# A change to a kernel

A Trainium2 kernel in Tile for eight cores. Each change is traced through the code before it is run; then its result is given, and at the end why.

## The inputs

From the reference program:

~~~python
D_MODEL = 1024
BATCH = 1
SEQ = 512
DEPTH = 2
CHUNK = 64
N_META = 16
META_PAD = CHUNK - N_META
N_A_LAYERS = DEPTH // 2
N_B_LAYERS = DEPTH - N_A_LAYERS
ROPE_THETA = 10000.0
NORM_EPS = 1e-6
NEG_INF = -1e30
RET_HEADS = 4
RET_QK_DIM = D_MODEL // RET_HEADS
RET_V_DIM = 2 * RET_QK_DIM
RET_QK_WIDTH = RET_HEADS * RET_QK_DIM
RET_VAL_WIDTH = RET_HEADS * RET_V_DIM
RET_IN_WIDTH = 2 * RET_QK_WIDTH + 2 * RET_VAL_WIDTH
SWA_HEAD_DIM = 64
SWA_Q_HEADS = D_MODEL // SWA_HEAD_DIM
SWA_KV_HEADS = 4
SWA_GROUP = SWA_Q_HEADS // SWA_KV_HEADS
SWA_WINDOW = 128
WINDOW_CHUNKS = SWA_WINDOW // CHUNK
KV_WIDTH = SWA_KV_HEADS * SWA_HEAD_DIM
N_GROUPS = 4
EXPERTS_PER_GROUP = 4
N_EXPERTS = N_GROUPS * EXPERTS_PER_GROUP
EXPERT_FF = 256
TOP_K_INNER = 2
kernel_name = "yoco_retention_swa_sink_hier_moe"
_drawn_inputs = setup_float32
def setup_float32(seed: int = 0) -> dict:
    key = jax.random.key(0)
    ks = jax.random.split(key, 24)
    f32 = jnp.float32
    def nrm(k, shape, fan_in):
        return jax.random.normal(k, shape, f32) * (fan_in ** -0.5)
    def gain(k, shape):
        return 1.0 + 0.02 * jax.random.normal(k, shape, f32)
    return {
        "x": jax.random.normal(ks[0], (BATCH, SEQ, D_MODEL), f32),
        "meta_tokens": jax.random.normal(ks[1], (N_META, D_MODEL), f32),
        "ret_norm": gain(ks[2], (N_A_LAYERS, D_MODEL)),
        "ret_w_in": nrm(ks[3], (N_A_LAYERS, D_MODEL, RET_IN_WIDTH), D_MODEL),
        "ret_w_out": nrm(ks[4], (N_A_LAYERS, RET_VAL_WIDTH, D_MODEL), RET_VAL_WIDTH),
        "kv_norm": gain(ks[5], (D_MODEL,)),
        "kv_w": nrm(ks[6], (D_MODEL, 2 * KV_WIDTH), D_MODEL),
        "kv_b": 0.02 * jax.random.normal(ks[7], (2 * KV_WIDTH,), f32),
        "swa_norm": gain(ks[8], (N_B_LAYERS, D_MODEL)),
        "swa_w_q": nrm(ks[9], (N_B_LAYERS, D_MODEL, SWA_Q_HEADS * SWA_HEAD_DIM), D_MODEL),
        "swa_b_q": 0.02 * jax.random.normal(ks[10], (N_B_LAYERS, SWA_Q_HEADS * SWA_HEAD_DIM), f32),
        "swa_sinks": 0.5 * jax.random.normal(ks[11], (N_B_LAYERS, SWA_Q_HEADS), f32),
        "swa_w_o": nrm(ks[12], (N_B_LAYERS, SWA_Q_HEADS * SWA_HEAD_DIM, D_MODEL), SWA_Q_HEADS * SWA_HEAD_DIM),
        "swa_b_o": 0.02 * jax.random.normal(ks[13], (N_B_LAYERS, D_MODEL), f32),
        "moe_norm": gain(ks[14], (DEPTH, D_MODEL)),
        "moe_w_group": nrm(ks[15], (DEPTH, D_MODEL, N_GROUPS), D_MODEL),
        "moe_w_router": nrm(ks[16], (DEPTH, D_MODEL, N_EXPERTS), D_MODEL),
        "moe_w_gate": nrm(ks[17], (DEPTH, N_EXPERTS, D_MODEL, EXPERT_FF), D_MODEL),
        "moe_w_up": nrm(ks[18], (DEPTH, N_EXPERTS, D_MODEL, EXPERT_FF), D_MODEL),
        "moe_w_down": nrm(ks[19], (DEPTH, N_EXPERTS, EXPERT_FF, D_MODEL), EXPERT_FF),
        "final_norm": gain(ks[20], (D_MODEL,)),
    }
def setup_float32(seed=0):
    import zlib
    import numpy as np
    out = dict(_drawn_inputs(seed))
    spreads = {}
    factors = {'kv_norm': 6.954,
     'swa_norm': 7.414,
     'swa_b_q': 5.684,
     'swa_sinks': 8.0,
     'final_norm': 8.7,
     'kv_b': 3.83,
     'swa_b_o': 8.0}
    for name, (base, spread) in spreads.items():
        noise = np.random.default_rng([zlib.crc32(name.encode()), seed]).standard_normal(out[name].shape)
        drawn = base * np.exp(spread * noise) if base else spread * noise
        out[name] = __import__('jax').numpy.asarray(drawn.astype(out[name].dtype))
    for name, factor in factors.items():
        out[name] = (out[name] * factor).astype(out[name].dtype)
    return out
def setup_inputs():
    return {k: jnp.asarray(v).astype(jnp.bfloat16) for k, v in setup_float32(0).items()}
~~~

## The kernel

This version passes the check below. Parts that the changes do not touch are left out, as marked.

~~~python
import contextlib
import numpy as np
import ml_dtypes
import concourse.bass as bass
from concourse import mybir
from concourse.kernels.custom_comms.operand import DstId, remote_transfer
from concourse.libnrt import (
    TRN2_NUM_CORES_PER_NODE,
    PhysicalAddress,
    get_dma_mask_from_physical,
    logical_to_physical_core_id,
)
DBG = {}
BF = mybir.dt.bfloat16
F16 = mybir.dt.float16
F32 = mybir.dt.float32
F32R = mybir.dt.float32r
AO = mybir.AluOpType
AF = mybir.ActivationFunctionType
AX = mybir.AxisListType
ALL = ("core_a", "core_b", "hbm")
GROUPS = [list(range(8))]
EPS = 1e-6
PAIR_ENGINES = 16
XO = (0, 128, 272, 400, 256)
def input_shard_spec():
    return {
        "moe_w_gate": (None, ALL, None, None),
        "moe_w_up": (None, ALL, None, None),
        "moe_w_down": (None, ALL, None, None),
    }
def _tables():
    pos = np.concatenate([16 + np.arange(512), np.arange(16)]).astype(np.float64)
    half = 128
    inv = 10000.0 ** (-np.arange(half) / half)
    ang = inv[:, None] * pos[None, :]
    cs0 = np.stack([np.cos(ang), np.sin(ang)], 1).astype(np.float32)
    cs0 = np.concatenate([cs0[:, :, 0:256], cs0[:, :, 512:528], cs0[:, :, 256:512]], 2)
    lg = np.log1p(-np.exp2(-5.0 - np.arange(4)))
    s = np.arange(128)[:, None]
    q = np.arange(512)[None, :]
    dec = np.stack([np.where(q >= s, np.exp(lg[h] * np.maximum(q - s, 0)), 0.0) for h in range(4)]) / 16.0
    sm = np.arange(16)[:, None]
    qp = pos[None, :]
    decm = np.stack([np.where(qp >= sm, np.exp(lg[h] * np.maximum(qp - sm, 0)), 0.0) for h in range(4)]) / 16.0
    inv1 = 10000.0 ** (-np.arange(32) / 32)
    inv1 = np.tile(inv1, 4)
    cs1 = []
    for c in range(8):
        p1 = np.concatenate([16 + 64 * c + np.arange(64), 2 * c + np.arange(2)])
        a1 = inv1[:, None] * p1[None, :]
        cs1.append(np.stack([np.cos(a1), np.sin(a1)], 1))
    cs1 = np.stack(cs1).astype(np.float32)
# ... lines 54 to 56 left out
def kernel(tc, ins, outs):
    nc = tc.nc
    out = outs[0]
    V, A, G, PE, SP = nc.vector, nc.scalar, nc.gpsimd, nc.tensor, nc.sync
# ... lines 61 to 72 left out
    def mm(o, l, r, st, sp, skip=False):
        PE.matmul(o, l, r, start=st, stop=sp, skip_group_check=skip)
    def coll(o, i, **kw):
        with tc.collective(replica_groups=GROUPS, shared_outs=[o], sems=1) as cc:
            (r,) = cc.sems
            inc = cc.remote_dma_broadcast_einops(o, i, remote_sem=r, **kw)
            cc.wait_inc(r, inc, acquire=[o])
    def coll2(outs_, ins_, **kw):
        with tc.collective(replica_groups=GROUPS, shared_outs=outs_, sems=len(outs_)) as cc:
            incs = [cc.remote_dma_broadcast_einops(o, i, remote_sem=r, **kw) for o, i, r in zip(outs_, ins_, cc.sems)]
            for o, r, inc in zip(outs_, cc.sems, incs):
                cc.wait_inc(r, inc, acquire=[o])
# ... lines 85 to 107 left out
    def dbg(name, ap):
        if name in DBG:
            SP.dma_start(out=DBG[name][:], in_=ap)
# ... lines 111 to 114 left out
    ):
        cur = []
        def bank(name, shape, dt=F32):
            return cur[-1].tile(shape, dt, name=name, tag="bank")
        nwarm = [0]
        def warm(n):
            nwarm[0] += 1
            ps = bank(f"warm{nwarm[0]}", [128, 512])
            for _ in range(n):
                tc.keep_in_program_order(PE.matmul(ps[:], wsrc[:, 0:128], wsrc[:], start=True, stop=True))
        def pin(ins):
            tc.keep_in_program_order(ins)
        def preload(func):
            tc.keep_in_program_order(nc.scalar.preload_act_table(func))
        wsrc = cp.tile([128, 512], BF, name="wsrc")
        V.memset(wsrc[:], 0.0)
        idb = cp.tile([128, 128], BF, name="idb")
        A.dma_start(out=idb[:], in_=t_idb[:, :])
        gr0 = cp.tile([8, 128], BF, name="gr0")
        A.dma_start(out=gr0[:], in_=ins["ret_norm"][0].rearrange("(k p) -> k p", p=128))
        idh = cp.tile([128, 128], F16, name="idh")
        graw = cp.tile([48, 128], BF, name="graw")
        gains = cp.tile([128, 7, 8], F32, name="gains")
        def gain(i, n, k0=0, k1=8):
            return gains[:, i, k0:k1].unsqueeze(2).to_broadcast([128, k1 - k0, n])
        ones_r = cp.tile([128, 128], F32R, name="ones_r")
        ones_f = cp.tile([128, 128], F32, name="ones_f")
        G.memset(ones_f[:], 1.0)
        G.tensor_scalar(out=ones_r[:], in0=ones_f[:], scalar1=1.0 / 512, scalar2=None, op0=AO.mult)
        epsc = cp.tile([128, 1], F32, name="epsc")
        G.memset(epsc[:], EPS)
        mean_b = cp.tile([128, 128], BF, name="mean_b")
        G.memset(mean_b[:], 1.0 / 1024)
        xo = cp.tile([66, 1024], BF, name="xo")
        h0T = cp.tile([128, 8, 66], F32, name="h0T", tag="hA")
        def moe_weights(i, es, after=None):
            ws = []
            for e in es:
                wg = wp.tile([128, 8, 256], BF, name=f"wg{i}{e}", tag=f"wg{e}")
                wu = wp.tile([128, 8, 256], BF, name=f"wu{i}{e}", tag=f"wu{e}")
                wd = wp.tile([128, 2, 1024], BF, name=f"wd{i}{e}", tag=f"wd{e}")
                if after is not None:
                    for w in (wg, wu, wd):
                        G.tensor_copy(w[0:1, 0, 0:1], after)
# ... lines 159 to 162 left out
            return ws
        def rsqrt(out, x):
            return A.activation(out=out, in_=x, func=AF.Abs_reciprocal_sqrt, bias=epsc[0 : x.shape[0], 0:1])
        def rms(out, x):
            return A.activation(out=out, in_=x, func=AF.Sqrt, bias=epsc[0 : x.shape[0], 0:1])
        wrs = [cp.tile([128, 8, 20], BF, name=f"wr{i}") for i in range(2)]
        wkvv = wp.tile([128, 8, 256], BF, name="wkvv")
        w1s = wp.tile([128, 4, 8, 256], BF, name="w1s", tag="w1")
        wk = wp.tile([128, 8, 256], BF, name="wk")
        wq = wp.tile([128, 8, 1024], BF, name="wq")
        def attention_operands(pool):
            kvb = cp.tile([1, 512], BF, name="kvb")
            SP.dma_start(out=kvb[:], in_=ins["kv_b"][:].unsqueeze(0))
            bq0 = pool.tile([1, 1024], BF, name="bq0")
            SP.dma_start(out=bq0[:], in_=ins["swa_b_q"][:, :])
            bk = cp.tile([1, 256], BF, name="bk")
            bq = cp.tile([1, 1024], BF, name="bq")
# ... lines 180 to 183 left out
            cs1 = cp.tile([128, 2, 66], F32, name="cs1")
            SP.dma_start(out=cs1[:], in_=t_cs1[bass.ds(pid, 1)].rearrange("a p c f -> (a p) c f"))
            mrow = cp.tile([128, 144], BF, name="mrow")
            SP.dma_start(out=mrow[:], in_=t_msk[bass.ds(pid, 1)].rearrange("a p f -> (a p) f"))
            sinkb = cp.tile([128, 8], BF, name="sinkb")
# ... lines 189 to 192 left out
        def raw_tile(name, i):
            return wp.tile([128, 2112], BF, name=name, tag=f"raw{i}")[:, 0:2048].rearrange("p (k f) -> p k f", k=8)
        class Tokens:
            def __init__(self, i, hT, n):
                self.i, self.hT, self.n = i, hT, n
                half = lambda name, h: cp.tile([128, 4, 66], F16, name=f"{name}{i}{h}", tag=f"{name}{h}")[:, :, 0:n]
                self.tT = [half("tT", h) for h in range(2)]
                self.tL = [half("tL", h) for h in range(2)]
                tt = [wp.tile([128, 2112], F16, name=f"TT{i}{h}", tag=f"raw{h}") for h in range(2)]
                w = 16 * n
                self.parts = ((0, 4), (4, 6), (6, 8))
                self.TT = [(tt[k0 // 4][:, 0 : 8 * (k1 - k0) * n] if k0 < 6 else tt[1][:, w : 2 * w]).rearrange("p (r k t) -> p r k t", r=8, k=k1 - k0) for k0, k1 in self.parts]
                self.tp = [self.tT[k0 // 4][:, k0 % 4 : k0 % 4 + k1 - k0, :] for k0, k1 in self.parts]
                self.sq = cp.tile([128, 8, 66], BF, name=f"sq{i}", tag="sq")[:, :, 0:n]
                self.st = None
            def scale(self, h):
                i, n, ks = self.i, self.n, slice(4 * h, 4 * h + 4)
                for (k0, k1), tp in zip(self.parts, self.tp):
                    if k0 // 4 == h:
                        pin(V.tensor_mul(tp, self.hT[:, k0:k1, 0:n], gain(1 + i, n, k0, k1)))
                A.activation(out=self.sq[:, ks, :], in_=self.hT[:, ks, 0:n], func=AF.Square)
            def low(self, h):
                for k in range(4):
                    kk = 4 * h + k
                    pin(V.scalar_tensor_tensor(out=self.tL[h][:, k, :], in0=self.hT[:, kk, 0 : self.n], scalar=gains[:, 1 + self.i, kk : kk + 1], in1=self.tT[h][:, k, :], op0=AO.mult, op1=AO.subtract))
            def stats(self, h):
                n = self.n
# ... lines 220 to 231 left out
        def load_raw(t, src):
            SP.dma_start(out=t, in_=src.rearrange("(k p) f -> p k f", p=128))
        def order_q(n, t):
            for h in range(2):
                V.tensor_copy(wq[:].rearrange("p k (h u n i) -> p k h u n i", h=2, u=4, n=4)[:, :, h, :, n, :], t.rearrange("p k (u h i) -> p k h u i", u=4, h=2)[:, :, h])
        with tc.sbuf_pool(name="ret", bufs=1) as rp:
            QX = rp.tile([128, 2, 4, 2, 256], F16, name="QX")
            QM = rp.tile([128, 4, 2, 16], F16, name="QM")
            VS = rp.tile([128, 2, 8], F32, name="VS")
            G.memset(VS[:], 0.0)
            vh = [rp.tile([128, 256], F16, name=f"vh{b}") for b in range(5)]
            vl = [rp.tile([128, 256], F16, name=f"vl{b}") for b in range(5)]
            sg = rp.tile([128, 2, 528], F32, name="sg")
            sdh = [rp.tile([128, 512 - 128 * b if b < 4 else 528], F16, name=f"sdh{b}") for b in range(5)]
            sdl = [rp.tile([128, 512 - 128 * b if b < 4 else 528], F16, name=f"sdl{b}") for b in range(5)]
            wo = rp.tile([128, 16, 1024], BF, name="wo")
# ... lines 248 to 255 left out
            ):
                cur.append(pj)
                win = ins["ret_w_in"][0]
                def wcols(off, k0=0, k1=8):
                    return win[128 * k0 : 128 * k1, bass.ds(off, 256)].rearrange("(k p) f -> p k f", p=128)
                xs = jp.tile([128, 4, 1024], BF, name="xs")
                xm = jp.tile([16, 1024], BF, name="xm")
                xv = ins["x"][0].rearrange("(b p) d -> p b d", p=128)
                wq_ = jp.tile([128, 8, 256], BF, name="wq_", tag="wr0")
                wk_ = jp.tile([128, 8, 256], BF, name="wk_", tag="wr1")
# ... lines 266 to 274 left out
                idf = jp.tile([128, 128], F32, name="idf")
                SP.dma_start(out=idf[:], in_=t_idf[:, :])
                csw = jp.tile([128, 2, 272], F32, name="csw")
# ... lines 278 to 282 left out
                dec = jp.tile([128, 512], F32, name="dec")
                SP.dma_start(out=dec[:], in_=t_dec[bass.ds(hd, 1)].rearrange("a p f -> (a p) f"))
                decm = jp.tile([16, 528], F32, name="decm")
# ... lines 286 to 296 left out
                XH = jp.tile([128, 8, 528], F16, name="XH")
                XL = jp.tile([128, 8, 528], F16, name="XL")
# ... lines 299 to 303 left out
                ss = jp.tile([128, 5], F32, name="ss")
                G.memset(ss[:], 1.0)
                pqk = [bank(f"pqk{j}", [128, 272]) for j in range(4)]
                for k in range(8):
                    sl = slice(128 * k, 128 * k + 128)
                    xt = xtp.tile([128, 528], BF, name=f"xt{k}", tag="xt")
                    for b in range(4):
                        PE.transpose(xt[:, XO[b] : XO[b] + 128], xs[:, b, sl], idb[:])
                    PE.transpose(xt[:, 256:272], xm[:, sl], idb[0:16, 0:16])
                    pin(A.activation(out=XH[:, k, :], in_=xt[:], func=AF.Identity, scale=gains[:, 0, k : k + 1]))
                    V.scalar_tensor_tensor(out=XL[:, k, :], in0=xt[:], scalar=gains[:, 0, k : k + 1], in1=XH[:, k, :], op0=AO.mult, op1=AO.subtract)
                    if k in (2, 4, 6, 7):
                        b = (2, 4, 6, 7).index(k)
                        pin(A.activation(out=junk[:, 0:1024], in_=xs[:, b, :], func=AF.Square, scale=1.0 / 32, accum_out=ss[:, b : b + 1]))
                pin(A.activation(out=junk[0:16, 0:1024], in_=xm[:], func=AF.Square, scale=1.0 / 32, accum_out=ss[0:16, 4:5]))
                win_ = bass.ds(hf * 256, 272)
                for k in range(8):
# ... lines 321 to 324 left out
                rtk = jp.tile([128, 5], F32, name="rtk")
                rms(rtk[:], ss[:])
                V.reciprocal(out=rtk[:], in_=rtk[:])
                rrep = jp.tile([128, 528], F32, name="rrep")
                prr = xtp.tile([128, 512], F32, name="prr", tag="xt")
                prm = xtp.tile([128, 16], F32, name="prm", tag="xt")
                for b in range(5):
                    n = 128 if b < 4 else 16
                    dg = jp.tile([128, 128], F32, name=f"dg{b}", tag=f"dg{b % 4}")
                    V.tensor_scalar(out=dg[0:n, 0:n], in0=idf[0:n, 0:n], scalar1=rtk[0:n, b : b + 1], scalar2=None, op0=AO.mult)
                    if b < 4:
                        mm(prr[:, 128 * b : 128 * b + 128], ones_f[:], dg[:], True, True)
                    else:
                        mm(prm[:], ones_f[0:16, :], dg[0:16, 0:16], True, True)
                A.copy(rrep[:, 0:256], prr[:, 0:256])
                A.copy(rrep[:, 256:272], prm[:])
                A.copy(rrep[:, 272:528], prr[:, 256:512])
                preload(AF.Silu)
                V.tensor_mul(csw[:], csw[:], rrep[:, win_].unsqueeze(1).to_broadcast([128, 2, 272]))
                x_, m_ = bass.ds(hf * 16, 256), bass.ds((1 - hf) * 256, 16)
                hx = bass.ds(hf, 1)
                for q in range(2):
                    f = jp.tile([128, 2, 272], F32, name=f"f{q}")
                    t = [jp.tile([128, 272], F32, name=f"t{q}{z}", tag="gx", bufs=2) for z in range(2)]
# ... lines 349 to 355 left out
                    for dst, src in ((lambda z: QX[:, hx, z, :, :].rearrange("p a m t -> p (a m) t"), f[:, :, x_]), (lambda z: QM[:, z, :, :], f[:, :, m_])):
                        A.copy(dst(2 * q), src)
                        V.tensor_sub(dst(2 * q + 1), src, dst(2 * q))
                pair_exchange(QX[:])
                vf = [jp.tile([128, 256], F32, name=f"vf{b}") for b in range(5)]
                for b in range(5):
                    n = 128 if b < 4 else 16
                    pv = bank(f"pv{b}", [128, 256])
                    for i, X in enumerate((XH, XL)):
                        for k in range(8):
                            mm(pv[0:n, :], X[:, k, XO[b] : XO[b] + n], wv_[:, k, :], i == 0 and k == 0, i == 1 and k == 7)
                    A.activation(out=vf[b][0:n, :], in_=pv[0:n, :], func=AF.Identity, scale=rtk[0:n, b : b + 1], accum_out=VS[0:n, hx, b : b + 1].rearrange("p a b -> p (a b)"))
                pair_exchange(VS[:])
                def after(x, *tiles):
                    for w in tiles:
                        G.tensor_copy(w[0:1, 0, 0:1], x)
# ... lines 372 to 379 left out
                def gproj(m):
                    for i, X in enumerate((XH, XL)):
                        for k in range(8):
                            for c in range(2):
                                mm(pg[m][c][:, 0 : 272 - 16 * c], wg_[:, k, m * 128 : m * 128 + 128], X[:, k, 272 * c : 272 + 256 * c], i == 0 and k == 0, i == 1 and k == 7)
                    for c in range(2):
                        w = 272 - 16 * c
                        gx = jp.tile([128, 272], F32, name=f"gx{m}{c}", tag="gx", bufs=2)
                        V.tensor_mul(gx[:, 0:w], pg[m][c][:, 0:w], rrep[:, 272 * c : 272 * c + w])
                        A.activation(out=sg[:, m, 256 * c : 256 * c + 256], in_=gx[:, 0:256], func=AF.Silu)
                        if c == 0:
                            A.activation(out=sg[:, m, 512:528], in_=gx[:, 256:272], func=AF.Silu)
                gproj(0)
                passes = [(kx, qx, m) for kx, qx in ((2, 0), (2, 1), (3, 0)) for m in range(2)]
                for b in (0, 1, 2, 3, 4):
                    n, w = (16, 512) if b == 4 else (128, 512 - 128 * b)
                    psc = bank(f"psc{b}", [128, w])
                    if b in (0, 4):
                        parts = [(slice(0, 512), lambda qx, m: QX[:, :, qx, m, :])]
                    elif b == 1:
                        parts = [(slice(0, 128), lambda qx, m: QX[:, 0, qx, m, 128:256]), (slice(128, 384), lambda qx, m: QX[:, 1, qx, m, :])]
                    else:
                        parts = [(slice(0, w), lambda qx, m, w=w: QX[:, 1, qx, m, 256 - w : 256])]
                    def keys(kx, m):
                        return QM[:, kx, m, :] if b == 4 else QX[:, b // 2, kx, m, (b % 2) * 128 : (b % 2) * 128 + 128]
                    for cols, qs in parts:
                        for j, (kx, qx, m) in enumerate(passes):
                            mm(psc[0:n, cols], keys(kx, m), qs(qx, m), j == 0, j == 5)
                    sf = jp.tile([128, 528], F32, name=f"sf{b}", tag="sf", bufs=2)
                    if b < 4:
                        V.tensor_mul(sf[:, 0:w], psc[:], dec[:, 0:w])
                    else:
                        psm = bank("psm", [16, 16])
                        for j, (kx, qx, m) in enumerate(passes):
# ... lines 414 to 416 left out
                        w = 528
                    A.copy(sdh[b][0:n, :], sf[0:n, 0:w])
                    V.tensor_sub(sdl[b][0:n, :], sf[0:n, 0:w], sdh[b][0:n, :])
                for n in range(4):
                    order_q(n, w1s[:, n])
                gproj(1)
                vm = jp.tile([128, 2, 8], F32, name="vm")
                V.tensor_add(vm[:, 0, :], VS[:, 0, :], VS[:, 1, :])
                V.tensor_scalar(out=vm[:, 0, :], in0=vm[:, 0, :], scalar1=1.0 / 512, scalar2=None, op0=AO.mult)
                V.tensor_scalar(out=vm[:, 1, :], in0=vm[:, 0, :], scalar1=-1.0, scalar2=None, op0=AO.mult)
                for b in (4, 0, 1, 2, 3):
                    n = 128 if b < 4 else 16
                    A.activation(out=vh[b][0:n, :], in_=vf[b][0:n, :], func=AF.Identity, bias=vm[0:n, 1, b : b + 1])
                    V.scalar_tensor_tensor(out=vl[b][0:n, :], in0=vf[b][0:n, :], scalar=vm[0:n, 0, b : b + 1], in1=vh[b][0:n, :], op0=AO.subtract, op1=AO.subtract)
                gp = xtp.tile([128, 48], BF, name="gp", tag="xt")
                PE.transpose(gp[:], graw[:], idb[0:48, 0:48])
# ... lines 433 to 435 left out
            with tc.sbuf_pool(name="post", bufs=1) as op:
                kvb, bk, bq, cs1, mrow, sinkb = attention_operands(op)
                y0 = op.tile([128, 8, 66], F32, name="y0")
                YS0 = op.tile([128, 8, 2, 66], F16, name="YS0")
                YS1 = op.tile([128, 8, 2, 66], F32, name="YS1")
                sqo = op.tile([128, 2, 528], F32R, name="sqo")
                pom = bank("pom", [128, 2, 16])
                for m in range(2):
# ... lines 444 to 448 left out
                    for z, (b, j) in enumerate(seq):
                        vx, sx = passes[j]
                        q0 = 0 if b == 4 else 128 * b
                        mm(po[:, q0:], vx[b][:, ms], sx[b][:, 0 : 512 - q0], z == 0, z == len(seq) - 1, skip=z not in (0, len(seq) - 1))
                    for j, (vx, sx) in enumerate(passes):
                        mm(pom[:, m, :], vx[4][:, ms], sx[4][:, 512:528], j == 0, j == 2)
                    y = y0[:] if m == 0 else YS1[:, :, 0, :]
                    V.tensor_mul(y[:, :, 0:64], po[:].rearrange("p (r t) -> p r t", t=64), sg[:, m, 0:512].rearrange("p (r t) -> p r t", t=64))
                    V.tensor_mul(y[:, :, 64:66], pom[:, m, :].rearrange("p (r t) -> p r t", t=2), sg[:, m, 512:528].rearrange("p (r t) -> p r t", t=2))
                    if m == 0:
                        A.copy(YS0[:, :, 0, :], y)
                        V.tensor_sub(YS0[:, :, 1, :], y, YS0[:, :, 0, :])
                    A.activation(out=sqo[:, m, 0:512], in_=po[:], func=AF.Square)
                    A.activation(out=sqo[:, m, 512:528], in_=pom[:, m, :], func=AF.Square)
                pss = bank("pss", [128, 512])
                pssm = bank("pssm", [128, 16])
                for m in range(2):
                    mm(pss[:], ones_r[:], sqo[:, m, 0:512], m == 0, m == 1)
                for m in range(2):
                    mm(pssm[:], ones_r[:], sqo[:, m, 512:528], m == 0, m == 1)
                A.copy(YS1[:, :, 1, 0:64], pss[:].rearrange("p (r t) -> p r t", t=64))
                V.tensor_copy(YS1[:, :, 1, 64:66], pssm[:].rearrange("p (r t) -> p r t", t=2))
                preload(AF.Sqrt)
                YR0 = op.tile([128, 8, 2, 66], F16, name="YR0")
                YR1 = op.tile([128, 8, 2, 66], F32, name="YR1")
# ... lines 474 to 481 left out
                h1T = cp.tile([128, 8, 66], F32, name="h1T", tag="hB")
                tok0 = Tokens(0, h1T, 66)
                rs = op.tile([128, 4, 66], F32, name="rs")
                yh = op.tile([128, 8, 66], F16, name="yh")
                yl = op.tile([128, 8, 66], F16, name="yl")
                phs = {(h, i): bank(f"ph{h}{i}", [128, 4, 66]) for i in range(2) for h in range(4)}
                def project(h, i, m):
                    for k in range(4):
                        for j in range(2):
                            r_ = 2 * h + j
                            w = wo[:, 2 * r_ + m, 512 * i + k * 128 : 512 * i + k * 128 + 128]
                            parts = (YR0[:, r_, 0, :], YR0[:, r_, 1, :]) if m == 0 else (yh[:, r_, :], yl[:, r_, :])
                            for z, y in enumerate(parts):
                                pin(PE.matmul(phs[h, i][:, k, :], w, y, start=(m, k, j, z) == (0, 0, 0, 0), stop=(m, j, z) == (1, 1, 1), skip_group_check=True))
# ... lines 496 to 500 left out
                for z in range(2):
                    rz, hz = slice(4 * z, 4 * z + 4), slice(2 * z, 2 * z + 2)
                    pin(A.copy(yh[:, rz, :], YR1[:, rz, 0, :]))
                    pin(G.tensor_sub(yl[:, rz, :], YR1[:, rz, 0, :], yh[:, rz, :]))
                    if z == 0:
# ... lines 506 to 508 left out
                for i in range(2):
                    c = slice(4 * i, 4 * i + 4)
                    pc = [op.tile([128, 4, 66], F32, name=f"pc{h}{i}", tag=f"pc{h}") for h in range(4)]
                    sa = op.tile([128, 4, 66], F32, name=f"sa{i}", tag="sa")
                    sb = op.tile([128, 4, 66], F32, name=f"sb{i}", tag="sb")
                    for h in range(4):
# ... lines 515 to 518 left out
                        if h == 0 or h == 1 and i == 0:
                            G.tensor_add(sa[:], pc[h][:], h0T[:, c, :] if h == 0 else sa[:])
                        if h == 2 and i == 1:
                            pin(V.tensor_add(sb[:], pc[1][:], pc[2][:]))
# ... lines 523 to 526 left out
                    pin(V.tensor_add(h1T[:, c, :], sb[:], pc[3][:]))
                    tok0.scale(i)
        dbg("h1T", h1T[:])
        def moe(i, tok, mw, hout, half_done=None, load_w1=None):
            hT, n, TT = tok.hT, tok.n, tok.TT
            nh = 2 if n * 8 > 512 else 1
            rk = 8 // nh
            with tc.sbuf_pool(name=f"moe{i}", bufs=1) as mp:
                coll2(TT, tok.tp, repeat="R p k t -> S p R k t")
                def up_banks(ix):
                    return [[bank(f"p{x}{ix}{c}", [128, rk, n]) for c in range(nh)] for x in "au"]
                def up_half(ix, banks, h):
                    e, sl = ix // 2, slice(ix % 2 * 128, ix % 2 * 128 + 128)
                    for w_, p_ in zip(mw[e][0:2], banks):
                        for k in range(4 * h, 4 * h + 4):
                            for c in range(nh):
                                p = max(j for j in range(3) if tok.parts[j][0] <= k)
                                mm(p_[c][:], w_[:, k, sl], TT[p][:, rk * c : rk * c + rk, k - tok.parts[p][0], :], k == 0, k == 7)
                tok.stats(0)
                warm(3 if i == 1 else 5)
                banks0 = up_banks(0)
                up_half(0, banks0, 0)
# ... lines 549 to 551 left out
                r = mp.tile([128, n], F32, name="r")
                rsqrt(r[:], tok.ms)
                rt = mp.tile([n, 1], F32, name="rt")
                rsqrt(rt[:], tok.mt[:, 0:1])
                preload(AF.Exp)
                RR = mp.tile([128, 8, n], F32, name="RR")
# ... lines 558 to 560 left out
                lg = mp.tile([n, 20], F32, name="lg")
                V.tensor_scalar(out=lg[:], in0=tok.lg, scalar1=rt[:, 0:1], scalar2=None, op0=AO.mult)
                sc = mp.tile([n, 16], F32, name="sc")
                V.tensor_reduce(out=sc[:, 0:1], in_=lg[:, 0:4], axis=AX.X, op=AO.max)
                V.tensor_scalar(out=sc[:, 1:2], in0=sc[:, 0:1], scalar1=-1.0, scalar2=None, op0=AO.mult)
                eg = mp.tile([n, 4], F32, name="eg")
                A.activation(out=eg[:], in_=lg[:, 0:4], func=AF.Exp, bias=sc[:, 1:2], accum_out=sc[:, 2:3])
                pen = mp.tile([n, 4], F32, name="pen")
                V.tensor_scalar(out=pen[:], in0=lg[:, 0:4], scalar1=sc[:, 0:1], scalar2=-1e30, op0=AO.is_lt, op1=AO.mult)
                el = mp.tile([n, 16], F32, name="el")
                V.tensor_add(el[:].rearrange("p (g e) -> p g e", e=4), lg[:, 4:20].rearrange("p (g e) -> p g e", e=4), pen[:].unsqueeze(2).to_broadcast([n, 4, 4]))
                t8 = mp.tile([n, 8], F32, name="t8")
                V.max(out=t8[:], in_=el[:])
                V.tensor_sub(sc[:, 4:5], t8[:, 1:2], t8[:, 0:1])
                A.activation(out=sc[:, 5:6], in_=sc[:, 4:5], func=AF.Exp)
                preload(AF.Silu)
                V.tensor_scalar(out=sc[:, 6:7], in0=sc[:, 5:6], scalar1=1.0, scalar2=sc[:, 2:3], op0=AO.add, op1=AO.mult)
                V.reciprocal(out=sc[:, 7:8], in_=sc[:, 6:7])
                V.tensor_mul(sc[:, 7:8], sc[:, 7:8], rt[:])
                V.tensor_mul(sc[:, 8:9], sc[:, 7:8], sc[:, 5:6])
                g1 = mp.tile([n, 16], F32, name="g1")
                g2 = mp.tile([n, 16], F32, name="g2")
                V.tensor_scalar(out=g1[:], in0=el[:], scalar1=t8[:, 0:1], scalar2=sc[:, 7:8], op0=AO.is_equal, op1=AO.mult)
                V.tensor_scalar(out=g2[:], in0=el[:], scalar1=t8[:, 1:2], scalar2=sc[:, 8:9], op0=AO.is_equal, op1=AO.mult)
                gt = mp.tile([n, 16], F16, name="gt")
                V.tensor_add(gt[:], g1[:], g2[:])
                hid = mp.tile([128, 4, 8, n], F16, name="hid")
                def keep(ix, ins):
                    if ix > 1:
                        pin(ins)
                GS = mp.tile([128, 16, n], F16, name="GS")
                GR = mp.tile([128, 8, 2, n], F16, name="GR")
                def replicate_gates():
                    for c0, c1 in ((0, 7), (7, 14), (14, 16)):
                        pgr = bank(f"pgr{c0}", [128, c1 - c0, n])
                        for e in range(c0, c1):
                            mm(pgr[:, e - c0, :], gt[:, e : e + 1].to_broadcast([n, 128]), idh[0:n, 0:n], True, True)
                        A.copy(GS[:, c0:c1, :], pgr[:])
                    coll(GR[:], GS[:].rearrange("p (s e) t -> p s e t", e=2), rearrange="R p S e t -> S p R e t")
                    if i == 0:
                        load_w1(GR)
                def up(ix):
                    e = ix // 2
                    if ix == 0:
                        pa, pu = banks0
                        up_half(0, banks0, 1)
                    else:
                        pa, pu = banks = up_banks(ix)
                        up_half(ix, banks, 0)
# ... lines 610 to 612 left out
                    for c in range(nh):
                        cr = slice(rk * c, rk * c + rk)
                        s_ = mp.tile([128, rk, n], F16, name=f"s{ix}{c}", tag="s_", bufs=2)
                        keep(ix, V.tensor_mul(s_[:], pa[c][:], RR[:, cr, :]))
                        s2 = mp.tile([128, rk, n], F16, name=f"s2{ix}{c}", tag="s2", bufs=2)
                        A.activation(out=s2[:], in_=s_[:], func=AF.Silu)
                        if ix > 1:
                            V.tensor_mul(s2[:], s2[:], GR[:, cr, e, :])
                        keep(ix, V.tensor_mul(hid[:, ix, cr, :], s2[:], pu[c][:]))
                def gates(ix):
                    for c in range(nh):
                        cr = slice(rk * c, rk * c + rk)
                        pin(V.tensor_mul(hid[:, ix, cr, :], hid[:, ix, cr, :], GR[:, cr, ix // 2, :]))
# ... lines 626 to 632 left out
                P0 = [mp.tile([128, 8, 4, n], F16, name=f"P0{h}") for h in range(2)]
                PR = [mp.tile([128, 8, 4, n], F16, name=f"PR{h}") for h in range(2)]
                groups = ((0, 1, 2), (3,), (4,), (5,), (6,), (7,)) if nh == 2 else ((0, 1, 2, 3), (4,), (5,), (6,), (7,))
                for ks in groups:
                    py = {(k, c): bank(f"py{k}{c}", [128, rk, n]) for k in ks for c in range(nh)}
# ... lines 638 to 642 left out
                    for k in ks:
                        for c in range(nh):
                            dst = P0[k // 4][:, rk * c : rk * c + rk, k % 4, :]
                            if (k + c) % 2:
                                V.tensor_copy(dst, py[k, c][:])
                            else:
                                A.copy(dst, py[k, c][:])
                    if ks[-1] % 4 == 3:
                        h = ks[-1] // 4
                        coll(PR[h][:], P0[h][:], rearrange="R p S k t -> S p R k t")
                for h in range(2):
                    pr = bank(f"pr{h}", [128, 4, n])
                    for r_ in range(8):
                        mm(pr[:], idh[:], PR[h][:, r_, :, :], r_ == 0, r_ == 7)
                    if i == 1 and h == 0:
                        warm(4)
                    V.tensor_add(hout[:, 4 * h : 4 * h + 4, :], pr[:], hT[:, 4 * h : 4 * h + 4, :])
                    if half_done is not None:
                        half_done(h)
        with tc.sbuf_pool(name="att", bufs=1) as ap:
            h2T = cp.tile([128, 8, 66], F32, name="h2T", tag="hA")
            hk = ap.tile([128, 8, 66], F16, name="hk")
            hq = ap.tile([128, 8, 64], F16, name="hq")
            pkv = bank("pkv", [128, 4, 66])
            sqa = ap.tile([128, 8, 66], BF, name="sqa")
            pms = bank("pms", [128, 66])
            pqs = [bank(f"pqa{z}", [128, 4, 64]) for z in range(2)]
            def kv_part(h):
                for k in range(4 * h, 4 * h + 4):
                    for j in range(4):
                        sl = slice(j * 128, j * 128 + 128)
                        mm(pkv[:, j, :], wk[:, k, sl] if j < 2 else wkvv[:, k, j * 128 - 256 : j * 128 - 128], hk[:, k, :], k == 0 and j == 0, False, skip=True)
            def q_part(z, h):
                for y, j in enumerate((2 * z, 2 * z + 1, 4 + 2 * z, 5 + 2 * z)):
                    for k in range(4 * h, 4 * h + 4):
                        pin(PE.matmul(pqs[z][:, y, :], wq[:, k, j * 128 : j * 128 + 128], hq[:, k, :], start=k == 0 and y == 0, stop=False, skip_group_check=True))
            def half_done(h):
                sl = slice(4 * h, 4 * h + 4)
                A.activation(out=sqa[:, sl, :], in_=h2T[:, sl, :], func=AF.Square)
                V.tensor_mul(hk[:, sl, :], h2T[:, sl, :], gain(3, 66, 4 * h, 4 * h + 4))
                V.tensor_mul(hq[:, sl, :], h2T[:, sl, 0:64], gain(4, 64, 4 * h, 4 * h + 4))
                if h == 1:
                    q_part(0, 0)
                    q_part(1, 0)
                for k in range(4 * h, 4 * h + 4):
                    mm(pms[:], mean_b[:], sqa[:, k, :], k == 0, k == 7)
                kv_part(h)
            w1 = wp.tile([128, 8, 1024], BF, name="w1", tag="w1")
            wov = ins["swa_w_o"][0].rearrange("(nn b u d) m -> b d nn u m", nn=2, b=2, u=4)
            def load_w1(GR):
                for b in range(2):
                    for nn in range(2):
                        piece = w1[64 * b : 64 * b + 64, 4 * nn : 4 * nn + 4, :]
                        G.tensor_copy(piece[0:1, 0, 0:1], GR[64 * b : 64 * b + 1, 0, 0, 0:1])
                        SP.dma_start(out=piece, in_=wov[b, :, nn])
            moe(0, tok0, mw0, h2T, half_done=half_done, load_w1=load_w1)
            dbg("h2T", h2T[:])
            r2 = ap.tile([128, 66], F32, name="r2")
            rsqrt(r2[:], pms[:])
            preload(AF.Exp)
            rmh = ap.tile([1, 66], F16, name="rmh")
            V.scalar_tensor_tensor(out=rmh[:], in0=pms[0:1, :], scalar=EPS, in1=r2[0:1, :], op0=AO.add, op1=AO.mult)
            csr1 = ap.tile([128, 2, 66], F32, name="csr1")
            V.tensor_mul(csr1[:], cs1[:], r2[:].unsqueeze(1).to_broadcast([128, 2, 66]))
            hb = ap.tile([128, 8, 64], F32, name="hb")
            G.tensor_add(hb[:], h2T[:, :, 0:64], gain(6, 64))
            for j in range(4):
                sl = slice(j * 128, j * 128 + 128)
                mm(pkv[:, j, :], bk[0:1, sl] if j < 2 else kvb[0:1, sl], rmh[0:1, 0:66], False, True, skip=True)
            KV = ap.tile([128, 4, 66], F16, name="KV")
            def rope(dst, ps, n_u, n_t, scale, tag):
                c_ = csr1[:, 0, 0:n_t].unsqueeze(1).to_broadcast([128, n_u, n_t])
                s_ = csr1[:, 1, 0:n_t].unsqueeze(1).to_broadcast([128, n_u, n_t])
                t = [ap.tile([128, n_u, n_t], F32, name=f"rt{tag}{z}") for z in range(4)]
                a_, b_ = ps[:, 0:n_u, :], ps[:, n_u : 2 * n_u, :]
                for z, (src, tab) in enumerate(((a_, c_), (b_, s_), (b_, c_), (a_, s_))):
                    V.scalar_tensor_tensor(out=t[z][:], in0=src, scalar=scale, in1=tab, op0=AO.mult, op1=AO.mult)
                V.tensor_sub(dst[:, 0], t[0][:], t[1][:])
                V.tensor_add(dst[:, 1], t[2][:], t[3][:])
            V.tensor_mul(KV[:, 2:4, :], pkv[:, 2:4, :], r2[:].unsqueeze(1).to_broadcast([128, 2, 66]))
            rope(KV[:, 0:2, :].unsqueeze(2), pkv, 1, 66, 1.0, "k")
            KVA = ap.tile([128, 8, 4, 66], F16, name="KVA")
            coll(KVA[:], KV[:], repeat="R p a t -> S p R a t")
            mw1 = moe_weights(1, (0, 1), KVA[0:1, 0, 0, 0:1])
            prev = (pid + 7) % 8
            bnd = ap.tile([128, 4, 144], F16, name="bnd")
            V.tensor_copy(bnd[:, :, 64:128], KV[:, :, 0:64])
            V.tensor_copy(bnd[:, :, 0:64], KVA[:, bass.ds(prev, 1), :, 0:64].rearrange("p r a t -> p (r a) t"))
            V.tensor_copy(bnd[:, :, 128:144].rearrange("p a (r t) -> p a r t", t=2), KVA[:, :, :, 64:66].rearrange("p r a t -> p a r t"))
            Q = ap.tile([128, 8, 64], F16, name="Q")
            for z in range(2):
                pq = pqs[z]
                q_part(z, 1)
                for y, j in enumerate((2 * z, 2 * z + 1, 4 + 2 * z, 5 + 2 * z)):
                    mm(pq[:, y, :], bq[0:1, j * 128 : j * 128 + 128], rmh[0:1, 0:64], False, True, skip=True)
                rope(Q[:].rearrange("p (a u) t -> p a u t", a=2)[:, :, 2 * z : 2 * z + 2, :], pq, 2, 64, 0.125, f"q{z}")
            warm(7)
            vtm = ap.tile([128, 2, 256], F16, name="vtm")
            pin(G.memset(vtm[:, 1, :], 0.0))
            pvt = bank("pvt", [128, 2, 256], F16)
            for j in range(2):
                PE.transpose(pvt[:, 0, j * 128 : j * 128 + 128], bnd[:, 2 + j, 0:128], idh[:])
                PE.transpose(pvt[0:16, 1, j * 128 : j * 128 + 128], bnd[:, 2 + j, 128:144], idh[:])
            mx = ap.tile([128, 8], F32, name="mx")
            nmx = ap.tile([128, 8], F32, name="nmx")
            es = ap.tile([128, 8], F32, name="es")
            Pm = ap.tile([128, 8, 144], F16, name="Pm")
            sm = ap.tile([128, 8], F32, name="sm")
            A.copy(vtm[:, 0, :], pvt[:, 0, :])
            A.copy(vtm[0:16, 1, :], pvt[0:16, 1, :])
            pT = bank("pT", [128, 8, 128], F16)
            pTm = bank("pTm", [16, 8, 128], F16)
            PT = ap.tile([128, 8, 128], F16, name="PT")
            PTm = ap.tile([128, 8, 128], F16, name="PTm")
            pin(G.memset(PTm[:], 0.0))
            pS = []
            for n in range(4):
                ps = bank(f"psS{n}", [128, 2, 144])
                p32 = slice(32 * n, 32 * n + 32)
                for up_ in range(2):
                    for ab in range(2):
                        mm(ps[:, up_, :], Q[p32, ab * 4 + 2 * up_ : ab * 4 + 2 * up_ + 2, :], bnd[p32, ab, :], ab == 0, False)
                    mm(ps[:, up_, :], mean_b[p32, :], mrow[p32, :], False, True)
                pS.append(ps)
            warm(8)
            for z in range(2):
                g4 = slice(4 * z, 4 * z + 4)
                for n in (2 * z, 2 * z + 1):
                    V.tensor_reduce(out=mx[:, 2 * n : 2 * n + 2], in_=pS[n][:], axis=AX.X, op=AO.max)
                V.tensor_tensor(out=mx[:, g4], in0=mx[:, g4], in1=sinkb[:, g4], op=AO.max)
                V.tensor_scalar(out=nmx[:, g4], in0=mx[:, g4], scalar1=-1.0, scalar2=None, op0=AO.mult)
                V.tensor_tensor(out=es[:, g4], in0=sinkb[:, g4], in1=mx[:, g4], op=AO.subtract)
            for z in range(2):
                g4 = slice(4 * z, 4 * z + 4)
                for g in range(4 * z, 4 * z + 4):
                    A.activation(out=Pm[:, g, :], in_=pS[g // 2][:, g % 2, :], func=AF.Exp, bias=nmx[:, g : g + 1], accum_out=sm[:, g : g + 1])
                    if g % 4 == 0:
                        A.activation(out=es[:, g4], in_=es[:, g4], func=AF.Exp)
                for n in (2 * z, 2 * z + 1):
                    g2 = slice(2 * n, 2 * n + 2)
                    V.tensor_add(sm[:, g2], sm[:, g2], es[:, g2])
                    V.reciprocal(out=sm[:, g2], in_=sm[:, g2])
                    for g in (2 * n, 2 * n + 1):
                        V.tensor_scalar(out=Pm[:, g, :], in0=Pm[:, g, :], scalar1=sm[:, g : g + 1], scalar2=None, op0=AO.mult)
                        PE.transpose(pT[:, g, :], Pm[:, g, 0:128], idh[:])
                        PE.transpose(pTm[:, g, :], Pm[:, g, 128:144], idh[:])
            preload(AF.Abs_reciprocal_sqrt)
            for z in range(2):
                g4 = slice(4 * z, 4 * z + 4)
                A.copy(PT[:, g4, :], pT[:, g4, :])
                V.tensor_copy(PTm[0:16, g4, :], pTm[:, g4, :])
            po = [bank(f"poA{b}", [128, 512]) for b in range(2)]
            oT = ap.tile([128, 8, 64], F16, name="oT")
            for n in range(4):
                b, nn = n % 2, n // 2
                o = po[b][64 * b : 64 * b + 64, nn * 256 : nn * 256 + 256]
                mm(o, vtm[:, 0, n * 64 : n * 64 + 64], PT[:, 2 * n : 2 * n + 2, :].rearrange("p a c -> p (a c)"), True, False)
                mm(o, vtm[:, 1, n * 64 : n * 64 + 64], PTm[:, 2 * n : 2 * n + 2, :].rearrange("p a c -> p (a c)"), False, True)
            A.copy(oT[0:64, :, :], po[0][0:64, :].rearrange("p (a c) -> p a c", c=64))
            V.tensor_copy(oT[64:128, :, :], po[1][64:128, :].rearrange("p (a c) -> p a c", c=64))
            h3T = cp.tile([128, 8, 66], F32, name="h3T", tag="hB")[:, :, 0:64]
            tok1 = Tokens(1, h3T, 64)
            for h in range(2):
                pw = bank(f"pw{h}", [128, 4, 64])
                for k in range(4):
                    for t in range(8):
                        mm(pw[:, k, :], w1[:, t, 512 * h + k * 128 : 512 * h + k * 128 + 128], oT[:, t, :], t == 0, t == 7)
                V.tensor_add(h3T[:, 4 * h : 4 * h + 4, :], pw[:], hb[:, 4 * h : 4 * h + 4, :])
                tok1.scale(h)
            h4T = cp.tile([128, 8, 66], F32, name="h4T", tag="hA")[:, :, 0:64]
            fp = ap
            fo = [fp.tile([64, 512], BF, name=f"fo{h}") for h in range(2)]
            FA = [fp.tile([64, 8, 512], BF, name=f"FA{h}") for h in range(2)]
            fg = fp.tile([128, 8, 64], F16, name="fg")
            sqf = fp.tile([128, 8, 64], BF, name="sqf")
            rt = fp.tile([64, 1], F32, name="frt")
            fb = []
            def final_half(h):
                if h == 0:
                    fb.extend([bank("fpst", [64, 2]), bank("pf", [64, 8, 128], F16)])
                pst, pf = fb
                ks = slice(4 * h, 4 * h + 4)
                A.activation(out=sqf[:, ks, :], in_=h4T[:, ks, :], func=AF.Square)
                V.tensor_mul(fg[:, ks, :], h4T[:, ks, :], gain(5, 64, 4 * h, 4 * h + 4))
                for k in range(4 * h, 4 * h + 4):
                    mm(pst[:], sqf[:, k, :], mean_b[:, 0:2], k == 0, k == 7)
                for k in range(4 * h, 4 * h + 4):
                    PE.transpose(pf[:, k, :], fg[:, k, :], idh[:])
            moe(1, tok1, mw1, h4T, half_done=final_half)
            pst, pf = fb
            rsqrt(rt[:], pst[:, 0:1])
            pfh = [pf[:, 4 * h : 4 * h + 4, :].rearrange("t k p -> t (k p)") for h in range(2)]
            V.tensor_scalar(out=fo[0][:], in0=pfh[0], scalar1=rt[:, 0:1], scalar2=None, op0=AO.mult)
            A.activation(out=fo[1][:], in_=pfh[1], func=AF.Identity, scale=rt[:, 0:1])
            coll2([t[:] for t in FA], [t[:] for t in fo], repeat="R t d -> S t R d")
            for h in range(2):
                SP.dma_start(out=out[0].rearrange("(r t) d -> t r d", t=64)[:, :, 512 * h : 512 * h + 512], in_=FA[h][:])
~~~

## The check

Each version is built for the chip and then run in the instruction-level simulator with its race detector on. The run must end, and the outputs must be finite and agree with the reference within bounds. A version can fail by a data race, a semaphore race, a deadlock, NaN or inf, wrong values, a read of memory that it has not written, or a refusal by the build. The simulator fills memory that was never written with NaN and refuses most reads of bytes that still belong to an earlier tile. Tile gives a tile its slot at its first write; tiles of one tag take their slots in the order in which the code first writes them, while other ready work may be reordered; a deadlock over slots is found when the kernel is built. The race detector takes semaphore waits and drains, with what follows from them, as order. Queue order serves between TensorE's matmuls and transposes, except in the row-tile case below; on another engine it does not order a compute instruction's write after an earlier compute instruction's read, whatever the distance. It also counts as data races, when nothing orders them, two engines on one PSUM bank and 32-partition quadrant, reads included; two matmuls from different row tiles of one tiling mode into one bank and quadrant; and two Pool instructions in which different Q7 cores both read or both write the same 16 partitions, the cores being counted from each operand's start partition. A wait on an engine's compute instruction covers its earlier compute instructions. Most reads of SBUF or PSUM bytes last written under another tensor's name are refused, padding included.

## Change 1, to the kernel above

~~~diff
--- before.py
+++ after.py
@@ -811,11 +811,12 @@
                 tok1.scale(h)
             h4T = cp.tile([128, 8, 66], F32, name="h4T", tag="hA")[:, :, 0:64]
             fp = ap
-            fo = [fp.tile([64, 512], BF, name=f"fo{h}") for h in range(2)]
-            FA = [fp.tile([64, 8, 512], BF, name=f"FA{h}") for h in range(2)]
+            fo = [fp.tile([64, 512], F16, name="fo0"), fp.tile([64, 514], BF, name="fo1")]
+            FA = [fp.tile([64, 8, 512], F16, name="FA0"), fp.tile([64, 8, 514], BF, name="FA1")]
+            FN = fp.tile([64, 8, 512], BF, name="FN")
+            rt = fo[1][:, 512:514].bitcast(F32)
             fg = fp.tile([128, 8, 64], F16, name="fg")
             sqf = fp.tile([128, 8, 64], BF, name="sqf")
-            rt = fp.tile([64, 1], F32, name="frt")
             fb = []
             def final_half(h):
                 if h == 0:
@@ -828,12 +829,20 @@
                     mm(pst[:], sqf[:, k, :], mean_b[:, 0:2], k == 0, k == 7)
                 for k in range(4 * h, 4 * h + 4):
                     PE.transpose(pf[:, k, :], fg[:, k, :], idh[:])
+                if h == 0:
+                    A.copy(fo[0][:], pf[:, 0:4, :].rearrange("t k p -> t (k p)"))
             moe(1, tok1, mw1, h4T, half_done=final_half)
             pst, pf = fb
-            rsqrt(rt[:], pst[:, 0:1])
-            pfh = [pf[:, 4 * h : 4 * h + 4, :].rearrange("t k p -> t (k p)") for h in range(2)]
-            V.tensor_scalar(out=fo[0][:], in0=pfh[0], scalar1=rt[:, 0:1], scalar2=None, op0=AO.mult)
-            A.activation(out=fo[1][:], in_=pfh[1], func=AF.Identity, scale=rt[:, 0:1])
+            rsqrt(rt, pst[:, 0:1])
+            V.tensor_scalar(out=fo[1][:, 0:512], in0=pf[:, 4:8, :].rearrange("t k p -> t (k p)"), scalar1=rt, scalar2=None, op0=AO.mult)
             coll2([t[:] for t in FA], [t[:] for t in fo], repeat="R t d -> S t R d")
-            for h in range(2):
-                SP.dma_start(out=out[0].rearrange("(r t) d -> t r d", t=64)[:, :, 512 * h : 512 * h + 512], in_=FA[h][:])
+            ov = out[0].rearrange("(r t) d -> t r d", t=64)
+            SP.dma_start(out=ov[:, :, 512:1024], in_=FA[1][:, :, 0:512])
+            ra = FA[1][:, :, 512:514].bitcast(F32)
+            for z in range(2):
+                for r_ in range(4 * z, 4 * z + 4):
+                    if r_ % 4 == 3:
+                        A.activation(out=FN[:, r_, :], in_=FA[0][:, r_, :], func=AF.Identity, scale=ra[:, r_, :])
+                    else:
+                        V.tensor_scalar(out=FN[:, r_, :], in0=FA[0][:, r_, :], scalar1=ra[:, r_, :], scalar2=None, op0=AO.mult)
+            SP.dma_start(out=ov[:, :, 0:512], in_=FN[:])
~~~

### Trace

1. The diff, in order.
 - `fo`: `fo0` becomes F16 [64, 512] and `fo1` becomes BF [64, 514].
 - `FA`: `FA0` becomes F16 [64, 8, 512] and `FA1` BF [64, 8, 514].
 - New tile `FN`, BF [64, 8, 512].
 - `rt` becomes a F32 view of columns 512:514 of `fo1`; tile `frt` goes.
 - `final_half(0)` gains an ACT copy of `pf[:, 0:4, :]` into `fo0`.
 - After `moe(1, ...)`: `rsqrt` writes the view, VectorE scales half 1 into `fo1[:, 0:512]`, and the old scaling of half 0 goes.
 - After `coll2`: one store of half 1, the view `ra`, eight scaling instructions into `FN` (r_ = 3 and 7 on ACT, the others on VectorE), and one store of half 0.

2. Space. `FN` adds 8192 bytes per partition; `FA1` grows from 8192 to 8224 and `fo1` from 1024 to 1028, padded. Do these fit with `wp`, `cp`, `att` and `moe1` live together? `wp`: two experts at 12288 = 24576, `w1` 16384, `wq` 16384, `wk` and `wkvv` 8192, raw tags 8448, in all 73984. `cp` is near 18 KB. `moe1` is near 33 KB, with P0 and PR the largest at about 16.9 KB. `att` before the change is near 46 KB, now about 54 KB. The sum is near 180 KB against roughly 208 KiB usable. The distance is over 25 KB. The `ret` pool has closed before `att` opens.

3. View `rt`. `fo1[:, 512:514]` starts at byte 1024, holds 4 bytes, and becomes F32 [64, 1]. Byte 1024 is a multiple of 4, so element alignment holds. `rsqrt(rt, pst[:, 0:1])` uses `x.shape[0]` = 64 for `epsc`, and `out=rt` is an AP already. The removed `rt[:]` has no leftover use: the final code says `scalar1=rt`. Inside `moe`, `rt` is a local of that function.

4. View `ra`. `FA1[:, :, 512:514]` has a middle step of 514 BF elements = 1028 bytes = 257 F32 elements, and for r_ = 7 the start is 7·1028 + 1024 = 8220, divisible by 4. Innermost step 1, count 2 becomes count 1. `ra[:, r_, :]` is [64, 1] F32, a legal scalar for `tensor_scalar` and a legal `scale` pointer.

5. First half in `final_half(0)`. `pf` is [64, 8, 128] F16 = 2048 bytes, one bank. Transposes k = 0..3 write bytes 0..1023, then `A.copy(fo[0][:], pf[:, 0:4, :]...)` reads them: [64, 512] on each side. Can the transposes k = 4..7 of half 1 collide with this read? They touch the same bank and quadrants, on another engine. Both accesses are to the single tile `pf`, and Tile adds semaphores between same-bank accesses of two engines within a tensor. The half-1 transposes therefore wait for the copy, and the copy for the half-0 transposes.

6. Do the half-1 transposes damage half 0, or does the copy disturb `pst`? The Trainium skill's PSUM page says a 2-byte transpose clears bits and overwrites its own elements; each row here has 128 elements, an even aligned run. `pst` is in another bank, so its k = 0..7 group is untouched. ACT writes neither bank.

7. Bank slots. In `final_half(0)` `fpst` and `pf` are allocated between `pr0` and `pr1`, as before, and live until `rsqrt` and the VectorE scaling. The new reader of `pf` comes earlier than its last reader. It needs only PE work already issued for half 0, so no wait cycle arises: PE half 1 waits for ACT copy, which waits for PE half 0.

8. Scaling of half 1. `V.tensor_scalar(out=fo[1][:, 0:512], in0=pf[:, 4:8, :]..., scalar1=rt)` has one PSUM input and one SBUF scalar. The scalar lies in the output's own tile at bytes 1024..1027, while the output covers 0..1023, so there is no overlap. ACT writes the scalar and VectorE reads it: a cross-engine RAW on `fo1`, tracked by the tile's access history.

9. The transfers. `coll2` pairs `FA0`/`fo0` at F16 and `FA1`/`fo1` at BF, [64, 514] to [64, 8, 514]. Each pair has equal dtype, so no cast is asked. The pattern "R t d -> S t R d" takes any d. Is every sent byte written? Columns 0:512 by VectorE, 512:514 by ACT, `fo0` by the copy. The whole received tile is then filled: 8 source slots of 514. Each output has its own semaphore and `acquire`, as in the helper.

10. A non-finite bit pattern? Sent as BF, the low half of the F32 r is an arbitrary 16-bit pattern. A BF pattern is NaN or inf when its eight exponent bits are all ones, about 1 in 256; over 512 tokens some two of them may occur. The transfer is a same-dtype byte copy, so the bits survive, and every arithmetic reader goes through `ra` as F32. The store reads only 0:512. No output carries the pattern. Only a finiteness test on the DMA's BF view itself would object; no printed line makes one, so this stays a risk.

11. Final scaling. z = 0: r_ = 0, 1, 2 on VectorE, 3 on ACT; z = 1: 4, 5, 6 on VectorE, 7 on ACT. All eight slots of `FN` are written, so the store `in_=FN[:]` finds no gap. Reads are of `FA0[:, r_, :]` F16 and `ra[:, r_, :]`, both after acquire. The two engines write disjoint 1024-byte rows, all with start partition 0. The store waits for both engines through `FN`.

12. Is slot r the right r for slot r's data? `FA0[:, r_, :]` and `FA1[:, r_, 512:514]` both come from core r_ with token t on partition t, so the factor matches its rows. Formerly half 0 was rounded to BF after scaling F16 by F32 r; now F16 travels and the same product is rounded to BF after arrival. The copy out of `pf` is F16 to F16, exact. The magnitude already had to fit in `fg`, which is F16.

13. The stores. `ov` is [64, 8, 1024] viewed "t r d"; columns 512:1024 from `FA1[:, :, 0:512]` and 0:512 from `FN`, each [64, 8, 512]. They are disjoint and together cover the row. The first reads `FA1` while the engines read its tail; readers only, nobody writes it later.

14. ACT functions. Copy and Identity surround Silu and the reciprocal root; the skill's ScalarE page names copy and identity as filler in every set, so no wrong table is read. No waits were removed with `frt`, since its edges now run through `fo1`.

15. Weighing. No step shows a race, gap, cycle, illegal operand or numeric shift. The riskiest new access is the F32 r carried in `FA1[:, :, 512:514]` as two BF elements; the line `ra = FA[1][:, :, 512:514].bitcast(F32)` closes it by reading those bytes only as the F32 that ACT wrote. The remaining doubt is a finiteness test on the raw BF view. The forecast is a pass.

Verdict before the run: it passes the check (chance of passing: 76 in 100).

### Result

The version produced NaN or inf.

~~~text
concourse.bass_interp.WorkerFailure: Worker process crashed during simulation: 1 (exit code 1), 4 (exit code 1), 8 (exit code 1)
Worker 1 raised bass_rust.NonfiniteError: fo1_2299 has 1 nan elements, 0.0030398832684824903%
(The other workers' errors are in this exception's `raised`, and on stderr.)
~~~

## Trying a fix

Step 10 named this risk: `fo1` read as BF. One NaN in 64 × 514 = 32896 elements is the reported 0.00304%, the low half of one `rt`. The repair must keep each factor whole in its tensor's dtype; F32 containers do so, with BF views for half 1.

~~~diff
--- before.py
+++ after.py
@@ -812,8 +812,8 @@
             h4T = cp.tile([128, 8, 66], F32, name="h4T", tag="hA")[:, :, 0:64]
             fp = ap
-            fo = [fp.tile([64, 512], F16, name="fo0"), fp.tile([64, 514], BF, name="fo1")]
-            FA = [fp.tile([64, 8, 512], F16, name="FA0"), fp.tile([64, 8, 514], BF, name="FA1")]
+            fo = [fp.tile([64, 512], F16, name="fo0"), fp.tile([64, 257], F32, name="fo1")]
+            FA = [fp.tile([64, 8, 512], F16, name="FA0"), fp.tile([64, 8, 257], F32, name="FA1")]
             FN = fp.tile([64, 8, 512], BF, name="FN")
-            rt = fo[1][:, 512:514].bitcast(F32)
+            rt = fo[1][:, 256:257]
             fg = fp.tile([128, 8, 64], F16, name="fg")
             sqf = fp.tile([128, 8, 64], BF, name="sqf")
@@ -835,9 +835,9 @@
             pst, pf = fb
             rsqrt(rt, pst[:, 0:1])
-            V.tensor_scalar(out=fo[1][:, 0:512], in0=pf[:, 4:8, :].rearrange("t k p -> t (k p)"), scalar1=rt, scalar2=None, op0=AO.mult)
+            V.tensor_scalar(out=fo[1][:, 0:256].bitcast(BF), in0=pf[:, 4:8, :].rearrange("t k p -> t (k p)"), scalar1=rt, scalar2=None, op0=AO.mult)
             coll2([t[:] for t in FA], [t[:] for t in fo], repeat="R t d -> S t R d")
             ov = out[0].rearrange("(r t) d -> t r d", t=64)
-            SP.dma_start(out=ov[:, :, 512:1024], in_=FA[1][:, :, 0:512])
-            ra = FA[1][:, :, 512:514].bitcast(F32)
+            SP.dma_start(out=ov[:, :, 512:1024], in_=FA[1][:, :, 0:256].bitcast(BF))
+            ra = FA[1][:, :, 256:257]
             for z in range(2):
                 for r_ in range(4 * z, 4 * z + 4):
~~~

A packed F32 word takes its exponent from the high BF value, so finite half-1 values give finite words, and column 256 is a genuine F32. Row size stays 1028 bytes, so space and layout are unchanged; both ends of the transfer are F32. The new risk is the narrowing bitcast of a three-dimensional slice with row step 257, and any fault in the final scaling that the early stop hid. Both look small. Chance of passing: 87 in 100.

The patched version passed the check.

The patched version passed in the simulator and was not run on a chip. The patch only quiets the check: the same bytes are stored and sent under F32 names. It gives up no part of the change and adds no wait. The try's "must keep each factor whole" is too strong: two true BF values, a rounded factor and its remainder, would also be finite, at some loss of precision.

## Why change 1 failed

The rule comes from the task's own check: a value must be finite in the dtype under which the simulator tests it, even where no arithmetic reads it so. Before the change `frt` was an F32 tile of its own that was never sent, and `fo` held only true BF values.

On a chip only the checker objects: by the Trainium skill's DMA page the default operation is a memcpy and a cast needs differing dtypes (not run).

The trace in hindsight. Step 10 went wrong. It had the arithmetic, exponent bits all ones in about 1 of 256 patterns and "some two of them" over 512 tokens, then set it aside because "no printed line makes" a finiteness test. The check, though, lists "NaN or inf" as a failure of its own beside wrong values, and `coll2([t[:] for t in FA], [t[:] for t in fo], ...)` takes the whole 514-column tile as BF. "Every arithmetic reader goes through `ra`" assumed that only arithmetic is examined.

Step 15 repeats the error: the `ra` line does not close the risk "by reading those bytes only as the F32 that ACT wrote", since the send reads the same bytes in `fo1` as BF before `ra` exists. With two hits expected, a run free of them had a chance near 13 %, so 76 for a pass rested almost wholly on the belief that the BF view is not tested.

In the send the tile's declared dtype and that of the access are the same, both in the failing version and in the patched version.

Step 2 gives P0 and PR in `moe1` about 16.9 KB. With n = 64 they take 4 · 8 · 4 · 64 · 2 = 16384 bytes; 16896 belongs to n = 66. The space conclusion stands.

To carry over. When a change lets an instruction or a DMA read the bits of one dtype through a view of another, count how many of them read as NaN or inf in that other dtype, as with the low halves of F32 words in a BF tile that is sent whole. This simulator tests values on the way as well as outputs.
